# A change to a kernel

A Trainium2 kernel in raw Bass. Each change is traced through the code before it is run; then its result is given, and at the end why.

## The inputs

From the reference program:

~~~python
D_MODEL = 1024
BATCH = 1
SEQ = 256
DEPTH = 2
DEC_BATCH = 1
DEC_SEQ = 256
PAST_LEN = 128
CHUNK = 128
A_GROUPS = 8
A_WIDTH = D_MODEL
A_GROUP_DIM = A_WIDTH // A_GROUPS
B_HEADS = 8
B_HEAD_DIM = D_MODEL // (2 * B_HEADS)
B_WIDTH = B_HEADS * 2 * B_HEAD_DIM
Q_BLOCK = 128
ATTN_SCALE = B_HEAD_DIM ** -0.5
N_BUCKETS = 32
MAX_DIST = 128
D_FF = 2816
CONV_W = 3
EPS = 1e-6
SPLITS = (A_WIDTH, 2 * A_WIDTH, 2 * A_WIDTH + B_WIDTH, 2 * A_WIDTH + 2 * B_WIDTH,
          2 * A_WIDTH + 3 * B_WIDTH, 2 * A_WIDTH + 3 * B_WIDTH + D_MODEL)
IN_COLS = 2 * A_WIDTH + 3 * B_WIDTH + 2 * D_MODEL
kernel_name = "hybrid_sgu_diffattn_encoder"
_drawn_inputs = setup_inputs
def setup_inputs(seed: int = 0) -> dict:
    key = jax.random.key(seed)
    ks = jax.random.split(key, 20)
    f32 = jnp.float32
    nrm = lambda k, shape, scale: jax.random.normal(k, shape, f32) * scale
    return {
        "x_prompt": nrm(ks[0], (BATCH, SEQ, D_MODEL), 1.0),
        "x_sample": nrm(ks[1], (DEC_BATCH, DEC_SEQ, D_MODEL), 1.0),
        "rel_bias": nrm(ks[2], (N_BUCKETS, B_HEADS), 0.5),
        "g_mix": 1.0 + nrm(ks[3], (DEPTH, D_MODEL), 0.02),
        "w_in": nrm(ks[4], (DEPTH, D_MODEL, IN_COLS), D_MODEL ** -0.5),
        "sgu_g": 1.0 + nrm(ks[5], (DEPTH, A_WIDTH), 0.02),
        "sgu_w": nrm(ks[6], (DEPTH, A_GROUPS, CHUNK, CHUNK), 0.5 * CHUNK ** -0.5),
        "sgu_b": 1.0 + nrm(ks[7], (DEPTH, A_GROUPS, CHUNK), 0.1),
        "lam_qk": nrm(ks[8], (DEPTH, 4, B_HEAD_DIM), 0.1),
        "sub_g": 1.0 + nrm(ks[9], (DEPTH, 2 * B_HEAD_DIM), 0.02),
        "w_br": nrm(ks[10], (DEPTH, 2, A_WIDTH, D_MODEL), A_WIDTH ** -0.5),
        "w_out": nrm(ks[11], (DEPTH, D_MODEL, D_MODEL), D_MODEL ** -0.5),
        "g_ffn": 1.0 + nrm(ks[12], (DEPTH, D_MODEL), 0.02),
        "w_up": nrm(ks[13], (DEPTH, D_MODEL, 2 * D_FF), D_MODEL ** -0.5),
        "conv_w": nrm(ks[14], (DEPTH, CONV_W, 2 * D_FF), CONV_W ** -0.5),
        "conv_b": nrm(ks[15], (DEPTH, 2 * D_FF), 0.02),
        "w_down": nrm(ks[16], (DEPTH, D_FF, D_MODEL), D_FF ** -0.5),
        "g_final": 1.0 + nrm(ks[17], (D_MODEL,), 0.02),
    }
def setup_inputs(seed=0):
    import zlib
    import numpy as np
    out = dict(_drawn_inputs(seed))
    spreads = {}
    factors = {'sgu_g': 8.0, 'sub_g': 5.281, 'g_ffn': 3.088, 'conv_b': 2.908, 'g_final': 2.869}
    for name, (base, spread) in spreads.items():
        noise = np.random.default_rng([zlib.crc32(name.encode()), seed]).standard_normal(out[name].shape)
        drawn = base * np.exp(spread * noise) if base else spread * noise
        out[name] = __import__('jax').numpy.asarray(drawn.astype(out[name].dtype))
    for name, factor in factors.items():
        out[name] = (out[name] * factor).astype(out[name].dtype)
    return out
~~~

## The kernel

This version passes the check below. Parts that the changes do not touch are left out, as marked.

~~~python
import math
import numpy as np
import concourse.bass as bass
from concourse import mybir
F32 = mybir.dt.float32
F32R = mybir.dt.float32r
ALU = mybir.AluOpType
ACT = mybir.ActivationFunctionType
AX = mybir.AxisListType
P = 128
D_MODEL = 1024
KT = D_MODEL // P
SEQ = 256
REQS = 2
N = REQS * SEQ
TOK = N // P
DEPTH = 2
HEADS = 8
GROUPS = 8
D_FF = 2816
FT = D_FF // P
CONV_W = 3
EPS = 1e-6
N_BUCKETS = 32
MAX_DIST = 128
ATTN_SCALE = 64 ** -0.5
CW = 256
PAIRS = D_MODEL // CW
FSLOT = D_FF // CW
DCH = [(0, 8), (8, 7), (15, 7)]
COL_U, COL_VA, COL_Q, COL_K, COL_VB, COL_GA, COL_GB = (D_MODEL * i for i in range(7))
S_R = 0
S_U = S_R + 4 * PAIRS
S_M1 = S_U + PAIRS
S_M2 = S_M1 + 2 * PAIRS
S_O = S_M2 + 2 * PAIRS
S_F = S_O + PAIRS
S_D = S_F + 2 * FSLOT
SLOTS = S_D + 3 * PAIRS
HALVES = 2 * SLOTS
EVACS = 2 * S_D + 2 * PAIRS
UNITS = 4 * HEADS
assert SLOTS % 2 == 0
def kd(s):
    s %= SLOTS
    return KD_BESIDE if 4 <= s < S_M1 else KD_FIRST if s < 4 else KD_REST
KD_FIRST, KD_BESIDE, KD_REST = 4, 1, 3
C_CONV = 0
C_NEXT = 4 * 2 * FT
C_FFN = C_NEXT + KT
C_FIRST = C_FFN + KT
C_SUB = C_FIRST + KT
C_ONE = C_SUB + 1
C_LAM = C_ONE + 1
C_SUBS = C_LAM + 1
NPAR = C_SUBS + 1
ROWS2 = C_ONE - P
def lam_init(layer):
    return 0.8 - 0.6 * math.exp(-0.3 * layer)
def bucket_onehot():
    f = np.float32
    half = N_BUCKETS // 2
    exact = half // 2
    rel = np.arange(-(SEQ - 1), SEQ)
    dist = np.abs(rel)
    big = exact + (np.log(np.maximum(dist, 1).astype(f) / f(exact)) / f(math.log(MAX_DIST / exact))
                   * f(half - exact)).astype(np.int32)
    bucket = np.where(rel > 0, half, 0) + np.where(dist < exact, dist, np.minimum(big, half - 1))
    return (bucket[None, :] == np.arange(N_BUCKETS)[:, None]).astype(f)
def encoder_kernel(nc, x_prompt, x_sample, rel_bias, g_mix, w_in, sgu_g, sgu_w, sgu_b, lam_qk, sub_g,
                   w_br, w_out, g_ffn, w_up, conv_w, conv_b, w_down, g_final, y_prompt, y_sample):
    onehot = nc.inline_tensor(bucket_onehot(), "bucket_onehot")
    x_spill = nc.dram_tensor("x_spill", [P, KT, N], F32, kind="Internal")
    bias_rows = nc.dram_tensor("bias_rows", [HEADS, P, 2 * SEQ], F32, kind="Internal")
    KB = 1024
    first_byte = -(-nc.sbuf_base // 64) * 64
    def sb(name, at_kb, shape, dt=F32):
        return nc.alloc_sbuf_tensor_at(name, shape, dt, offset=first_byte + int(at_kb * KB))
# ... lines 79 to 85 left out
    def small(name, shape):
        t = nc.alloc_sbuf_tensor_at(name, shape, F32, offset=first_byte + small_at[0])
        small_at[0] += -(-4 * math.prod(shape[1:]) // 32) * 32
        assert small_at[0] <= 87 * KB
        return t
# ... lines 91 to 96 left out
    eps = small("eps", [P, 1])
    neg_max = [small(f"neg_max{i}", [P, 2]) for i in range(2)]
    exp_sum = [small(f"exp_sum{i}", [P, 2]) for i in range(2)]
    map_wt = [small(f"map_wt{i}", [P, 2]) for i in range(2)]
    va_sq = small("va_sq", [P, TOK, PAIRS])
    va_rms = small("va_rms", [P, TOK])
    conv_par = small("conv_par", [P, 4, 2, 2])
    lam_s = small("lam_s", [P, DEPTH, 2])
    lam_e = small("lam_e", [P, DEPTH, 2])
    va = sb("va", 87, [P, PAIRS, TOK, CW])
    half_m = sb("half_m", 87, [P, KT, N])
    yb_hi = sb("yb_hi", 103, [P, HEADS, N], F32R)
    yb_lo = sb("yb_lo", 119, [P, HEADS, N], F32R)
    m_hi = sb("m_hi", 103, [P, KT, N], F32R)
    m_lo = sb("m_lo", 119, [P, KT, N], F32R)
    q_st = [sb(f"q_st{i}", kb, [P, 2, N], F32R) for i, kb in enumerate((163, 131, 151))]
    k_hi = [sb(f"k_hi{i}", kb, [P, 2, N], F32R) for i, kb in enumerate((195, 135, 155))]
    k_lo = [sb(f"k_lo{i}", kb, [P, 2, N], F32R) for i, kb in enumerate((199, 139, 159))]
    qk_f32 = [sb(f"qk_f32_{i}", 115 + 2 * i, [P, N]) for i in range(2)]
    v_tok = [sb(f"v_tok{i}", 143 + 4 * i, [P, TOK, CW]) for i in range(2)]
    x_res = sb("x_res", 135, [P, KT, N])
    u_t = sb("u_t", 151, [P, KT, N])
    bias_t = sb("bias_t", 167, [P, HEADS, 3 * P])
    logit = [sb(f"logit{i}", 179 + 2 * i, [P, 2, SEQ]) for i in range(2)]
    attn = [sb(f"attn{i}", 183 + i, [P, SEQ]) for i in range(2)]
    attn_t = [sb(f"attn_t{i}", 185 + 2 * i, [P, 2, SEQ]) for i in range(2)]
    head_o = sb("head_o", 189, [P, N])
    head_sq = sb("head_sq", 191, [P, N])
    head_rms = sb("head_rms", 193, [P, N])
    sgu_raw = sb("sgu_raw", 167, [P, GROUPS, P])
    sgu_t = sb("sgu_t", 203, [P, GROUPS, P])
    gain_b = sb("gain_b", 135, [P, D_MODEL])
    sbias_b = sb("sbias_b", 139, [P, GROUPS, P])
# ... lines 130 to 138 left out
    g_hi = sb("g_hi", 87, [P, FT, N], F32R)
    g_lo = sb("g_lo", 151, [P, FT, N], F32R)
    up = [sb(f"up{i}", 131 + 2 * i, [P, REQS, SEQ]) for i in range(2)]
    conv = [sb(f"conv{i}", 195 + 2 * i, [P, REQS, SEQ]) for i in range(2)]
    act = [sb(f"act{i}", 199 + 2 * i, [P, REQS, SEQ]) for i in range(2)]
    gated = [sb(f"gated{i}", 203 + 2 * i, [P, N]) for i in range(2)]
    x_tok = sb("x_tok", 103, [P, TOK, D_MODEL])
    par_rows = sb("par_rows", 151, [P, DEPTH, 2, P])
    lam_in = sb("lam_in", 153, [P, DEPTH, 4, 64])
    lam_pr = sb("lam_pr", 155, [P, DEPTH, 2, 64])
    buckets = sb("buckets", 157, [N_BUCKETS, 2 * SEQ - 1])
    table = sb("table", 159, [N_BUCKETS, HEADS])
    bias_v = sb("bias_v", 187, [HEADS, 2 * SEQ])
    gain_fin = sb("gain_fin", 199, [P, D_MODEL])
    y_tok = sb("y_tok", 151, [P, TOK, D_MODEL])
    bank = [nc.alloc_psum_tensor(f"bank{i}", [P, 512], F32) for i in range(8)]
    PAR_BANK = 4
    LOGIT, TRANS, HEAD = 4, 6, 7
    def f32(ap):
        return ap.bitcast(F32)
    sem = nc.alloc_semaphore
    ident_ok = sem("ident_ok")
    consts = sem("consts")
    raw_in = [sem(f"raw_in{i}") for i in range(2)]
    hi_split = sem("hi_split")
    lo_vector = sem("lo_vector")
    lo_pool = sem("lo_pool")
    proj_done = sem("proj_done")
    evacuated = sem("evacuated")
    xg_hi_ok, xg_lo_ok = sem("xg_hi_ok"), sem("xg_lo_ok")
    sq_ok = sem("sq_ok")
    sum_ok = sem("sum_ok")
    ss_done = sem("ss_done")
    log_ok, rms_ok = sem("log_ok"), sem("rms_ok")
    rms_t, rms_col_ok = sem("rms_t"), sem("rms_col_ok")
    par_ok = sem("par_ok")
    qk_hi_ok = sem("qk_hi_ok")
    qk_lo_vector = sem("qk_lo_vector")
    k_lo_pool = sem("k_lo_pool")
    spilled, reloaded = sem("spilled"), sem("reloaded")
    bias_in, sguw_in, sgu_in = sem("bias_in"), sem("sguw_in"), sem("sgu_in")
    sguw_t, sguw_ok = sem("sguw_t"), sem("sguw_ok")
    qk_done, biased, max_ok, exp_ok = sem("qk_done"), sem("biased"), sem("max_ok"), sem("exp_ok")
    recip_ok, wt_ok, map1_ok, attn_ok = sem("recip_ok"), sem("wt_ok"), sem("map1_ok"), sem("attn_ok")
    trans_done, attn_t_ok, pv_done = sem("trans_done"), sem("attn_t_ok"), sem("pv_done")
    head_o_ok, head_sq_ok, head_ss = sem("head_o_ok"), sem("head_sq_ok"), sem("head_ss")
    head_ln_ok, head_rms_ok, head_y_ok = sem("head_ln_ok"), sem("head_rms_ok"), sem("head_y_ok")
    yb_hi_ok, yb_lo_ok = sem("yb_hi_ok"), sem("yb_lo_ok")
    va_sq_ok, va_sum_ok, va_ln_ok, va_rms_ok = sem("va_sq_ok"), sem("va_sum_ok"), sem("va_ln_ok"), sem("va_rms_ok")
    va_n_ok, mixed, mix_b_ok, mix_y_ok = sem("va_n_ok"), sem("mixed"), sem("mix_b_ok"), sem("mix_y_ok")
    ya_hi_ok, ya_lo_ok = sem("ya_hi_ok"), sem("ya_lo_ok")
    gate_ok, merged_ok, m_hi_ok, m_lo_ok = sem("gate_ok"), sem("merged_ok"), sem("m_hi_ok"), sem("m_lo_ok")
    conv_par_ok, conv1_ok, conv0_ok, conv2_ok = sem("conv_par_ok"), sem("conv1_ok"), sem("conv0_ok"), sem("conv2_ok")
    act_ok, gated_ok, g_hi_ok, g_lo_ok = sem("act_ok"), sem("gated_ok"), sem("g_hi_ok"), sem("g_lo_ok")
# ... lines 193 to 198 left out
    Y_ORDER = range(TOK)
    Y_BANKS = (4, 5, 6, 0, 1)
    PAR_LOADS = 7
    SETUP_EVACS = KT
    def evac_n(l, e):
        return l * EVACS + (SETUP_EVACS + e + 1)
    def slot_evac(s, half):
        return 2 * s + half
    def down_evac(pair, half):
        return 2 * S_D + 2 * pair + half
    def proj_n(l, s, half, off=0):
        return l * HALVES + off + (2 * s + half + 1)
    def units(i):
        return i // 4, (i // 2) % 2, i % 2
# ... lines 213 to 215 left out
    def _(sp):
# ... lines 217 to 219 left out
        with sp.Fori(0, DEPTH) as l:
            def load(s, src, off=0, n=8):
                sp.wait_ge(lo_vector, l * SLOTS + off + (s + 1))
                sp.wait_ge(lo_pool, l * SLOTS + off + (s + 1))
                sp.dma_start(raw[s % 2][:, 0:n, :], src).then_inc(raw_in[s % 2], 16)
            def block_of(w, col, kt=(0, 8)):
                v = w[bass.ds(l, 1)].rearrange("a (t p) c -> p (a t) c", p=P)
                return v[:, kt[0]:kt[0] + kt[1], bass.ds(col, CW)]
# ... lines 228 to 247 left out
            sbias_row = sgu_b[bass.ds(l, 1)].rearrange("a g t -> (a g t)").partition_broadcast(P)
            sp.wait_ge(qk_done, l * UNITS + UNITS)
            sp.dma_start(gain_b[:, :], gain_row)\
              .then_inc(sgu_in, 16)
# ... lines 252 to 267 left out
            with sp.Fori(0, PAIRS // 2) as j:
                for n in range(2):
                    for c, kt in enumerate(DCH):
                        load(S_D + 3 * n + c, block_of(w_down, (2 * j + n) * CW, kt), off=6 * j, n=kt[1])
        sp.wait_ge(lo_vector, DEPTH * SLOTS + 1)
# ... lines 273 to 276 left out
        sp.wait_ge(spilled, 16 * DEPTH)
        for n, t in enumerate(Y_ORDER):
            sp.wait_ge(y_ok[n % 2], n // 2 + 1)
            y = (y_prompt, y_sample)[t // 2]
            sp.dma_start(y[0, (t % 2) * P:(t % 2 + 1) * P, :], y_tok[:, t, :]).then_inc(y_out, 16)
        sp.wait_ge(y_out, 16 * TOK)
    @block.gpsimd
    def _(pool):
        nc.gpsimd.memset(ident[:, :], 0.0).then_inc(ident_ok, 1)
        pool.wait_ge(ident_ok, 1)
        nc.gpsimd.affine_select(out=ident[:, :], in_=ident[:, :], compare_op=ALU.not_equal, fill=1.0, base=0,
                                pattern=[[-1, P]], channel_multiplier=1).then_inc(ident_ok, 1)
        nc.gpsimd.memset(junk[:, :], 0.0).then_inc(lo_pool, 2)
        def add_squares(norm):
            for m in range(1, KT):
                pool.wait_ge(sq_ok, norm * KT + (m + 1))
                if m == 1:
                    nc.gpsimd.tensor_tensor(sq_sum[:, :], sq[0][:, :], sq[1][:, :], ALU.add).then_inc(sum_ok, 1)
                else:
                    pool.wait_ge(sum_ok, norm * (KT - 1) + (m - 1))
                    nc.gpsimd.tensor_tensor(sq_sum[:, :], sq_sum[:, :], sq[m % 2][:, :], ALU.add)\
                      .then_inc(sum_ok, 1)
                yield m
        for m in add_squares(0):
            if m == 1:
                pool.wait_ge(hi_split, 2)
                nc.gpsimd.tensor_tensor(w_lo[0][:, kd(0):, :], raw[0][:, kd(0):, :], f32(w_hi[0][:, kd(0):, :]), ALU.subtract)\
                  .then_inc(lo_pool, 1)
        with pool.Fori(0, DEPTH) as l:
            def split(s, off=0, n=8):
                p_ = s % 2
                pool.wait_ge(hi_split, 2 * (l * SLOTS + off) + 2 * (s + 1))
                nc.gpsimd.tensor_tensor(w_lo[p_][:, kd(s):n, :], raw[p_][:, kd(s):n, :], f32(w_hi[p_][:, kd(s):n, :]),
                                        ALU.subtract).then_inc(lo_pool, 1)
            def k_parts(p, half):
                t, hi, lo = qk_f32[half], k_hi[(2 * p + half) % 3], k_lo[(2 * p + half) % 3]
                pool.wait_ge(qk_hi_ok, l * 16 + 4 * p + (half + 3))
                for m in range(2):
                    rows = slice(64 * m, 64 * m + 64)
                    nc.gpsimd.tensor_tensor(lo[rows, m, :], t[rows, :], f32(hi[rows, m, :]), ALU.subtract)\
                      .then_inc(k_lo_pool, 1)
                    pool.wait_ge(k_lo_pool, l * 16 + 4 * p + (2 * half + m + 1))
            split(1)
            for p in range(PAIRS):
                split(4 * p + 2)
                k_parts(p, 0)
                split(4 * p + 3)
                k_parts(p, 1)
                split(4 * p + 4)
                split(4 * p + 5)
            split(S_U + 2)
            split(S_U + 3)
            with pool.Fori(0, (S_O - S_M1) // 2) as t:
                for n in range(2):
                    split(S_M1 + n, off=2 * t)
            sums = add_squares(2 * l + 1)
            for n in range(PAIRS + 2):
                split(S_O + n)
                for _ in range((0, 0, 1, 2, 2, 2)[n]):
                    next(sums)
            with pool.Fori(1, FSLOT) as i:
                for n in range(2):
                    split(S_F + n, off=2 * i)
# ... lines 340 to 350 left out
    def _(sc):
        def norm_operands(norm, m, ready, scale, first=False):
            sc.wait_ge(evacuated, ready)
            nc.scalar.activation(xg_hi[:, m, :], x_res[:, m, :], ACT.Identity, scale=scale).then_inc(xg_hi_ok, 1)
            if m >= 2:
                sc.wait_ge(sum_ok, norm * (KT - 1) + max(1, m - 2))
            elif not first:
                sc.wait_ge(sum_ok, norm * (KT - 1))
            nc.scalar.activation(sq[m % 2][:, :], x_res[:, m, :], ACT.Square).then_inc(sq_ok, 1)
        def split_slot(l, s, off=0, n=8, free=True):
            sc.wait_ge(raw_in[s % 2], (l * SLOTS + off) * 8 + 16 * (s // 2 + 1))
            if free:
                sc.wait_ge(proj_done, proj_n(l, s - 2, 1, 2 * off))
            nc.scalar.activation(w_hi[s % 2][:, 0:kd(s), :], raw[s % 2][:, 0:kd(s), :], ACT.Copy).then_inc(hi_split, 1)
            nc.scalar.activation(w_hi[s % 2][:, kd(s):n, :], raw[s % 2][:, kd(s):n, :], ACT.Copy).then_inc(hi_split, 1)
        def norm_rms(norm):
            sc.wait_ge(ss_done, norm + 1)
            nc.scalar.activation(ln_buf[:, :], bank[HEAD][:, :], ACT.Ln, scale=1.0 / D_MODEL, bias=eps[:, :])\
              .then_inc(log_ok, 1)
            sc.wait_ge(log_ok, norm + 1)
            nc.scalar.activation(rms[:, :], ln_buf[:, :], ACT.Exp, scale=-0.5).then_inc(rms_ok, 1)
        for l in range(DEPTH):
            cw = conv_w[l].rearrange("j (t p) -> (j t) p", p=P)
            nxt = g_mix[l + 1] if l + 1 < DEPTH else g_final
            rows = [(cw, CONV_W * 2 * FT), (conv_b[l].rearrange("(t p) -> t p", p=P), 2 * FT),
                    (nxt.rearrange("(t p) -> t p", p=P), KT), (g_ffn[l].rearrange("(t p) -> t p", p=P), KT),
                    (g_mix[l].rearrange("(t p) -> t p", p=P), KT), (sub_g[l:l + 1, :], 1)]
            at = 0
            for src, n in rows:
                done = 0
                while done < n:
# ... lines 382 to 397 left out
        nc.scalar.activation(lam_e[:, :, :], lam_s[:, :, :], ACT.Exp).then_inc(lam_e_ok, 1)
        sc.wait_ge(setup_c, 2 * DEPTH + 1)
        nc.scalar.dma_start(bias_rows.ap()[:, :, 0:2 * SEQ - 1],
                            bias_v[:, 0:2 * SEQ - 1].unsqueeze(1).to_broadcast([HEADS, P, 2 * SEQ - 1]))\
          .then_inc(bias_out, 16)
        with sc.Fori(0, DEPTH) as l:
            def split(s, off=0, n=8, free=True):
                split_slot(l, s, off, n, free)
            def qk_hi(p, o):
                h, t = 2 * p + o % 2, qk_f32[o % 2]
                sc.wait_ge(evacuated, evac_n(l, slot_evac(S_R + 4 * p + o // 2, o % 2)))
                if h >= 3:
                    sc.wait_ge(qk_done, l * UNITS + 4 * (h - 2))
                if (p, o) == (0, 3):
                    sc.wait_ge(spilled, l * 16 + 16)
                for m in range(2):
                    rows, other = slice(64 * m, 64 * m + 64), slice(64 - 64 * m, 128 - 64 * m)
                    dst = (q_st if o < 2 else k_hi)[h % 3]
                    last = nc.scalar.activation(dst[rows, m, :], t[rows, :], ACT.Copy)
                    if o >= 2:
                        last = nc.scalar.activation(dst[other, m, :], t[rows, :], ACT.Copy)
                last.then_inc(qk_hi_ok, 1)
            def exps(r, i):
                a = 8 * r + i
                sc.wait_ge(max_ok, l * UNITS + a + 1)
                for m in range(2):
                    nc.scalar.activation(logit[i % 2][:, m, :], logit[i % 2][:, m, :], ACT.Exp,
                                         bias=neg_max[i % 2][:, m:m + 1],
                                         accum_out=exp_sum[i % 2][:, m:m + 1]).then_inc(exp_ok, 1)
            def turned(r, i):
                a, j, (_h, _r, qt) = 8 * r + i, i // 2, units(i)
                sc.wait_ge(trans_done, l * UNITS + a + 1)
                if 4 * r + j >= 2 and qt == 0:
                    sc.wait_ge(pv_done, l * 16 + 4 * r + j - 1)
                nc.scalar.activation(attn_t[j % 2][:, :, qt * P:(qt + 1) * P],
                                     bank[TRANS][:, 0:2 * P].rearrange("p (k q) -> p k q", k=2), ACT.Copy)\
                  .then_inc(attn_t_ok, 1)
            def head_out(h):
                if h:
                    sc.wait_ge(yb_lo_ok, l * HEADS + h)
                sc.wait_ge(pv_done, l * 16 + 2 * h + 2)
                nc.scalar.activation(head_o[:, :], bank[HEAD][:, :], ACT.Copy).then_inc(head_o_ok, 1)
                sc.wait_ge(head_o_ok, l * HEADS + h + 1)
                nc.scalar.activation(head_sq[:, :], head_o[:, :], ACT.Square).then_inc(head_sq_ok, 1)
            def head_norm(h):
                sc.wait_ge(head_ss, l * HEADS + h + 1)
                nc.scalar.activation(head_rms[:, :], bank[HEAD][:, :], ACT.Ln, scale=1.0 / P, bias=eps[:, :])\
                  .then_inc(head_ln_ok, 1)
                sc.wait_ge(head_ln_ok, l * HEADS + h + 1)
                nc.scalar.activation(head_rms[:, :], head_rms[:, :], ACT.Exp, scale=-0.5).then_inc(head_rms_ok, 1)
            def head_hi(h):
                sc.wait_ge(head_y_ok, l * HEADS + h + 1)
                nc.scalar.activation(yb_hi[:, h, :], head_o[:, :], ACT.Copy).then_inc(yb_hi_ok, 1)
            def va_squares(p, half):
                sc.wait_ge(evacuated, evac_n(l, slot_evac(S_R + 4 * p + 3, half)))
                for t in (2 * half, 2 * half + 1):
                    n = 4 * p + t
                    if n:
                        sc.wait_ge(va_sq_ok, l * 16 + n)
                    nc.scalar.activation(junk[:, :], va[:, p, t, :], ACT.Square,
                                         accum_out=va_sq[:, t, p:p + 1]).then_inc(va_sq_ok, 1)
            def attention_window(r, i):
                if r and i < 2:
                    turned(r - 1, 6 + i)
                if i >= 2:
# ... lines 463 to 513 left out
            def sigmoid(s, off, half):
                sc.wait_ge(evacuated, evac_n(l, slot_evac(s, half)) + 2 * off)
                nc.scalar.activation(gate[half][:, :], gate[half][:, :], ACT.Sigmoid).then_inc(gate_ok, 1)
            def gating_hi(j, half):
                sc.wait_ge(mix_y_ok, l * 8 + j * 2 + (half + 1))
                nc.scalar.activation(ya_hi[:, bass.ds(2 * j + half, 1), :].rearrange("p a n -> p (a n)"),
                                     mix[half][:, :], ACT.Copy).then_inc(ya_hi_ok, 1)
            split(S_M1 + 1)
            turned(PAIRS - 1, 6)
# ... lines 523 to 539 left out
            with sc.Fori(0, PAIRS) as j:
# ... lines 541 to 544 left out
                for half in range(2):
                    sc.wait_ge(merged_ok, l * 8 + j * 2 + (half + 1))
                    nc.scalar.activation(m_hi[:, bass.ds(2 * j + half, 1), :].rearrange("p a n -> p (a n)"),
                                         merged[half][:, :], ACT.Copy).then_inc(m_hi_ok, 1)
            for n in range(PAIRS):
                split(S_O + n + 1)
# ... lines 551 to 553 left out
            def conv_centre(ab, i, half):
                sc.wait_ge(evacuated, evac_n(l, slot_evac(S_F + ab, half)) + 4 * i)
                if (ab, half) == (0, 0):
                    sc.wait_ge(conv_par_ok, l * FSLOT + i + 1)
                nc.scalar.activation(conv[half][:, :, :], up[half][:, :, :], ACT.Identity,
                                     bias=conv_par[:, 3, ab, half:half + 1],
                                     scale=conv_par[:, 1, ab, half:half + 1]).then_inc(conv1_ok, 1)
# ... lines 561 to 576 left out
            def gated_hi(i, half):
                sc.wait_ge(gated_ok, (l * FSLOT + i) * 2 + (half + 1))
                nc.scalar.activation(g_hi[:, bass.ds(2 * i + half, 1), :].rearrange("p a n -> p (a n)")
                                     if not isinstance(i, int) else g_hi[:, 2 * i + half, :],
                                     gated[half][:, :], ACT.Copy).then_inc(g_hi_ok, 1)
            mlp(0, first=True)
            with sc.Fori(1, FSLOT) as i:
# ... lines 584 to 599 left out
        for t in Y_ORDER[1::2]:
            nc.scalar.activation(y_tok[:, t, :], y_tok[:, t, :], ACT.Copy, scale=rms_col[:, t:t + 1]).then_inc(y_ok[1], 1)
    @block.vector
    def _(ve):
# ... lines 604 to 606 left out
        def take_parameters(l):
            for b in range(2):
                ve.wait_ge(par_t, 2 * l + b + 1)
                n = P if b == 0 else ROWS2
                nc.vector.tensor_copy(par_all[:, l, b * P:b * P + n], bank[PAR_BANK + 2 * (l % 2) + b][:, 0:n])\
                  .then_inc(setup_c, 1)
        take_parameters(0)
        def split_x(norm, m, ready, gain):
            ve.wait_ge(evacuated, ready)
            ve.wait_ge(xg_hi_ok, norm * KT + (m + 1))
            nc.vector.scalar_tensor_tensor(xg_lo[:, m, :], x_res[:, m, :], gain, f32(xg_hi[:, m, :]),
                                           ALU.mult, ALU.subtract).then_inc(xg_lo_ok, 1)
        def copy_x(m):
            ve.wait_ge(setup_t, m + 1)
            nc.vector.tensor_copy(x_res[:, m, :], bank[m % 4][:, :]).then_inc(evacuated, 1)
        copy_x(0)
        for m in range(KT):
# ... lines 624 to 628 left out
            if m == 1:
                ve.wait_ge(hi_split, 1)
                nc.vector.tensor_tensor(w_lo[0][:, 0:kd(0), :], raw[0][:, 0:kd(0), :], f32(w_hi[0][:, 0:kd(0), :]),
                                        ALU.subtract).then_inc(lo_vector, 1)
        for l in range(1, DEPTH):
            take_parameters(l)
# ... lines 635 to 642 left out
        for l in range(DEPTH):
            nc.vector.tensor_tensor(lam_s[:, l, 0:1], lam_e[:, l, 1:2], lam_e[:, l, 0:1], ALU.subtract)\
              .then_inc(lam_ok, 1)
        ve.wait_ge(lam_ok, DEPTH)
# ... lines 647 to 653 left out
        ve.wait_ge(setup_t, KT + 1)
        nc.vector.tensor_copy(bias_v[:, 0:2 * SEQ - 1], bank[4][0:HEADS, 0:2 * SEQ - 1]).then_inc(setup_c, 1)
        ve.wait_ge(lam_ok, 3 * DEPTH)
        with ve.Fori(0, DEPTH) as l:
            par_of_l = par_all[:, bass.ds(l, 1), :].rearrange("p a c -> p (a c)")
            ve.wait_ge(xg_lo_ok, l * 16 + 8)
            nc.vector.tensor_copy(par[:, :], par_of_l)\
              .then_inc(par_ok, 1)
            def split(s, off=0):
                p_ = s % 2
                ve.wait_ge(hi_split, 2 * (l * SLOTS + off) + (2 * s + 1))
                nc.vector.tensor_tensor(w_lo[p_][:, 0:kd(s), :], raw[p_][:, 0:kd(s), :], f32(w_hi[p_][:, 0:kd(s), :]),
                                        ALU.subtract).then_inc(lo_vector, 1)
            def qk_lo(p, o):
                h, t = 2 * p + o % 2, qk_f32[o % 2]
                hi, lo = ((q_st, q_st) if o < 2 else (k_hi, k_lo))
                ve.wait_ge(qk_hi_ok, l * 16 + 4 * p + (o + 1))
                for m in range(2):
                    rows, other = slice(64 * m, 64 * m + 64), slice(64 - 64 * m, 128 - 64 * m)
                    last = nc.vector.tensor_tensor(lo[h % 3][other, m, :], t[rows, :], f32(hi[h % 3][rows, m, :]),
                                                   ALU.subtract)
                last.then_inc(qk_lo_vector, 1)
            def per_token(ap, t, n):
                return rms_col[:, t:t + 2].unsqueeze(2).to_broadcast([P, 2, n])
            def evac_round(p, n, half):
                s = S_R + 4 * p + n
                b = bank[2 * (s % 2) + half]
                ve.wait_ge(proj_done, proj_n(l, s, half))
                if n < 2:
                    if n == 0 and p == 0 and half == 0:
                        ve.wait_ge(rms_ok, 2 * l + 1)
                    if n or p:
                        ve.wait_ge(qk_lo_vector, l * 16 + 4 * p + (2 * n + half - 1))
                    if n == 0 and p:
                        ve.wait_ge(k_lo_pool, l * 16 + 4 * p + (2 * half - 2))
                    nc.vector.tensor_tensor(qk_f32[half][:, :], b[:, :], rms[:, :], ALU.mult).then_inc(evacuated, 1)
                else:
                    t = 2 * half
                    if n == 2 and p == 0 and half == 0:
                        ve.wait_ge(rms_col_ok, l + 1)
                        ve.wait_ge(spilled, l * 16 + 16)
                    if n == 2 and p >= 2 and half == 0:
                        ve.wait_ge(pv_done, l * 16 + 4 * (p - 1))
                    dst = v_tok[p % 2][:, t:t + 2, :] if n == 2 else va[:, p, t:t + 2, :]
                    nc.vector.tensor_tensor(dst, b[:, :].rearrange("p (t c) -> p t c", t=2),
                                            per_token(rms_col, t, CW), ALU.mult).then_inc(evacuated, 1)
            def softmax_in(r, i):
                a, (hh, _r, qt) = 8 * r + i, units(i)
                if a == 0:
                    ve.wait_ge(bias_in, l * 16 + 16)
                ve.wait_ge(qk_done, l * UNITS + a + 1)
                head = 2 * r + hh
                rel = bias_t[:, head:head + 1, P - qt * P:P - qt * P + SEQ].to_broadcast([P, 2, SEQ])
                nc.vector.scalar_tensor_tensor(
                    logit[i % 2][:, :, :], bank[LOGIT + i % 2][:, :].rearrange("p (m k) -> p m k", m=2),
                    ATTN_SCALE, rel, ALU.mult, ALU.add).then_inc(biased, 1)
                ve.wait_ge(biased, l * UNITS + a + 1)
                nc.vector.tensor_reduce(neg_max[i % 2][:, :], logit[i % 2][:, :, :], AX.X, ALU.max, negate=True)\
                  .then_inc(max_ok, 1)
            def softmax_out(r, i):
                a = 8 * r + i
                ve.wait_ge(exp_ok, l * 2 * UNITS + 2 * a + 2)
                nc.vector.reciprocal(map_wt[i % 2][:, :], exp_sum[i % 2][:, :]).then_inc(recip_ok, 1)
                ve.wait_ge(recip_ok, l * UNITS + a + 1)
                nc.vector.tensor_tensor(map_wt[i % 2][:, :], map_wt[i % 2][:, :], par[:, C_ONE:C_LAM + 1], ALU.mult)\
                  .then_inc(wt_ok, 1)
                ve.wait_ge(wt_ok, l * UNITS + a + 1)
                if a >= 2:
                    ve.wait_ge(trans_done, l * UNITS + a - 1)
                nc.vector.tensor_scalar(attn[i % 2][:, :], logit[i % 2][:, 1, :], map_wt[i % 2][:, 1:2], None,
                                        ALU.mult).then_inc(map1_ok, 1)
                ve.wait_ge(map1_ok, l * UNITS + a + 1)
                nc.vector.scalar_tensor_tensor(attn[i % 2][:, :], logit[i % 2][:, 0, :], map_wt[i % 2][:, 0:1],
                                               attn[i % 2][:, :], ALU.mult, ALU.add).then_inc(attn_ok, 1)
            def head_y_(h):
                if h:
                    ve.wait_ge(yb_lo_ok, l * HEADS + h)
                ve.wait_ge(head_rms_ok, l * HEADS + h + 1)
                nc.vector.scalar_tensor_tensor(head_o[:, :], head_o[:, :], par[:, C_SUBS:C_SUBS + 1],
                                               head_rms[:, :], ALU.mult, ALU.mult).then_inc(head_y_ok, 1)
            def head_lo(h):
                ve.wait_ge(yb_hi_ok, l * HEADS + h + 1)
                nc.vector.tensor_tensor(yb_lo[:, h, :], head_o[:, :], f32(yb_hi[:, h, :]), ALU.subtract)\
                  .then_inc(yb_lo_ok, 1)
            ve.wait_ge(par_ok, l + 1)
# ... lines 739 to 781 left out
                def tile(t, half):
                    return t[:, bass.ds(2 * j + half, 1), :].rearrange("p a n -> p (a n)")
# ... lines 784 to 823 left out
                def tile(t, half):
                    return t[:, bass.ds(2 * j + half, 1), :].rearrange("p a n -> p (a n)")
# ... lines 826 to 853 left out
            def mlp(i):
# ... lines 855 to 859 left out
                def count(ab, half):
                    return (l * FSLOT + i) * 4 + 2 * ab + half + 1
                def evacuate(ab, half):
                    if ab:
                        ve.wait_ge(conv2_ok, count(ab, half) - 2)
                    ve.wait_ge(proj_done, proj_n(l, S_F + ab, half, 4 * i))
                    nc.vector.tensor_tensor(up[half][:, :, :].rearrange("p r n -> p (r n)"), bank[2 * ab + half][:, :],
                                            rms[:, :], ALU.mult).then_inc(evacuated, 1)
                def convolve(ab, half):
                    c, u, k = conv[half], up[half], count(ab, half)
                    ve.wait_ge(conv1_ok, k)
                    nc.vector.scalar_tensor_tensor(c[:, :, 1:SEQ], u[:, :, 0:SEQ - 1], conv_par[:, 0, ab, half:half + 1],
                                                   c[:, :, 1:SEQ], ALU.mult, ALU.add).then_inc(conv0_ok, 1)
                    ve.wait_ge(conv0_ok, k)
                    nc.vector.scalar_tensor_tensor(c[:, :, 0:SEQ - 1], u[:, :, 1:SEQ], conv_par[:, 2, ab, half:half + 1],
                                                   c[:, :, 0:SEQ - 1], ALU.mult, ALU.add).then_inc(conv2_ok, 1)
                    if ab:
                        ve.wait_ge(conv2_ok, k)
# ... lines 878 to 897 left out
            def gated_lo(i, half):
                def tile(t):
                    return t[:, 2 * i + half, :] if isinstance(i, int) else \
                        t[:, bass.ds(2 * i + half, 1), :].rearrange("p a n -> p (a n)")
                ve.wait_ge(g_hi_ok, (l * FSLOT + i) * 2 + (half + 1))
                nc.vector.tensor_tensor(tile(g_lo), gated[half][:, :], f32(tile(g_hi)), ALU.subtract)\
                  .then_inc(g_lo_ok, 1)
# ... lines 905 to 931 left out
    def _(pe):
        pe.wait_ge(ident_ok, 2)
        pe.wait_ge(consts, 2)
        def turn_parameters(l):
            pe.wait_ge(par_in[l], 16 * PAR_LOADS)
            for b in range(2):
                n = P if b == 0 else ROWS2
                nc.tensor.transpose(bank[PAR_BANK + 2 * (l % 2) + b][:, 0:n], par_rows[0:n, l, b, :], ident[0:n, 0:n])\
                  .then_inc(par_t, 1)
        turn_parameters(0)
        pe.wait_ge(x_in, 32)
        for m in range(KT):
            if m >= 4:
                pe.wait_ge(evacuated, m - 3)
            for t in range(TOK):
                last = nc.tensor.transpose(bank[m % 4][:, t * P:(t + 1) * P], x_tok[:, t, m * P:(m + 1) * P], ident[:, :])
            last.then_inc(setup_t, 1)
        for l in range(1, DEPTH):
            if l >= 2:
# ... lines 951 to 956 left out
        with pe.Fori(0, DEPTH) as l:
            def split_ready(s, off=0):
                pe.wait_ge(lo_vector, l * SLOTS + off + (s + 3))
            def split_ready_rest(s, off=0):
                pe.wait_ge(lo_pool, l * SLOTS + off + (s + 3))
            def product(out, s, half, x_hi, x_lo, kt, k0=0, first=True, last=True, before_k=None, k_pool=None):
                cols, w = slice(half * P, (half + 1) * P), s % 2
                for k in range(kt):
                    if k == kd(s) and k_pool is not None:
                        k_pool()
                    if before_k is not None:
                        before_k(k)
                    a = k0 + k
                    nc.tensor.matmul(out, w_hi[w][:, k, cols], x_hi[:, a, :], start=first and k == 0, stop=False)
                    nc.tensor.matmul(out, w_hi[w][:, k, cols], x_lo[:, a, :], start=False, stop=False)
                    mm = nc.tensor.matmul(out, w_lo[w][:, k, cols], x_hi[:, a, :], start=False,
                                          stop=last and k == kt - 1)
                return mm
            def bank_free(s, half, off=0):
                if s >= 2:
                    pe.wait_ge(evacuated, evac_n(l, slot_evac(s - 2, half)) + 2 * off)
                else:
                    pe.wait_ge(evacuated, evac_n(l, 2 * s + half - 4))
            def feature_half(s, half, x_hi, x_lo, off=0, before_k=None):
                w = s % 2
                if half == 0:
                    split_ready(s, off)
                bank_free(s, half, off)
                product(bank[2 * w + half][:, :], s, half, x_hi, x_lo, KT, before_k=before_k,
                        k_pool=(lambda: split_ready_rest(s, off)) if half == 0 else None).then_inc(proj_done, 1)
            def token_half(s, half):
                w = s % 2
# ... lines 989 to 991 left out
                for a in range(2):
                    t = slice((2 * half + a) * P, (2 * half + a + 1) * P)
                    out = bank[2 * w + half][:, a * CW:(a + 1) * CW]
                    for k in range(KT):
                        if k == kd(s) and half == 0 and a == 0:
                            split_ready_rest(s)
                        nc.tensor.matmul(out, xg_hi[:, k, t], w_hi[w][:, k, :], start=k == 0, stop=False)
                        nc.tensor.matmul(out, xg_lo[:, k, t], w_hi[w][:, k, :], start=False, stop=False)
                        mm = nc.tensor.matmul(out, xg_hi[:, k, t], w_lo[w][:, k, :], start=False, stop=k == KT - 1)
                mm.then_inc(proj_done, 1)
            def sum_partitions(norm):
                pe.wait_ge(sum_ok, (norm + 1) * (KT - 1))
                nc.tensor.matmul(bank[HEAD][:, :], ones[:, :], sq_sum[:, :], start=True, stop=True).then_inc(ss_done, 1)
            def logits(r, i):
                a, (hh, req, qt) = 8 * r + i, units(i)
                h = (2 * r + hh) % 3
                if i == 0:
                    pe.wait_ge(qk_lo_vector, l * 16 + 4 * r + 4)
                    pe.wait_ge(k_lo_pool, l * 16 + 4 * r + 4)
                    if r == 0:
                        pe.wait_ge(sguw_ok, l * 2 + 2)
                if a >= 2:
                    pe.wait_ge(biased, l * UNITS + a - 1)
                q0 = req * SEQ + qt * P
                for m in range(2):
                    for k_part in (k_hi, k_lo):
                        mm = nc.tensor.matmul(bank[LOGIT + i % 2][:, m * SEQ:(m + 1) * SEQ], q_st[h][:, m, q0:q0 + P],
                                              k_part[h][:, m, req * SEQ:(req + 1) * SEQ],
                                              start=k_part is k_hi, stop=k_part is k_lo)
                mm.then_inc(qk_done, 1)
            def turn(r, i):
                a = 8 * r + i
                pe.wait_ge(attn_ok, l * UNITS + a + 1)
                if a:
                    pe.wait_ge(attn_t_ok, l * UNITS + a)
                for kt in range(2):
                    mm = nc.tensor.transpose(bank[TRANS][:, kt * P:(kt + 1) * P], attn[i % 2][:, kt * P:(kt + 1) * P],
                                             ident[:, :])
                mm.then_inc(trans_done, 1)
            def values(r, j):
                hh, req, st, n = j // 2, j % 2, r % 2, 4 * r + j
                pe.wait_ge(attn_t_ok, l * UNITS + 2 * n + 2)
                if j == 0:
                    pe.wait_ge(evacuated, evac_n(l, slot_evac(S_R + 4 * r + 2, 1)))
                if req == 0 and n:
                    pe.wait_ge(head_ln_ok, l * HEADS + n // 2)
                for kt in range(2):
                    mm = nc.tensor.matmul(bank[HEAD][:, req * SEQ:(req + 1) * SEQ],
                                          v_tok[st][:, 2 * req + kt, hh * P:(hh + 1) * P], attn_t[j % 2][:, kt, :],
                                          start=kt == 0, stop=kt == 1)
                mm.then_inc(pv_done, 1)
            def head_sum(h):
                pe.wait_ge(head_sq_ok, l * HEADS + h + 1)
                nc.tensor.matmul(bank[HEAD][:, :], ones[:, :], head_sq[:, :], start=True, stop=True).then_inc(head_ss, 1)
            def x_ready(norm):
                return lambda k: pe.wait_ge(xg_lo_ok, norm * KT + (k + 1))
            for n in range(4):
                for half in range(2):
                    if n < 2:
                        feature_half(S_R + n, half, xg_hi, xg_lo,
                                     before_k=x_ready(2 * l) if n + half == 0 else None)
                    else:
                        token_half(S_R + n, half)
                    if n == 0 and half == 1:
                        pe.wait_ge(par_ok, l + 1)
                        sum_partitions(2 * l)
                    if n == 1 and half == 0:
                        pe.wait_ge(rms_ok, 2 * l + 1)
                        for t in range(TOK):
                            mm = nc.tensor.transpose(bank[HEAD][:, t * P:(t + 1) * P], rms[:, t * P:(t + 1) * P], ident[:, :])
                        mm.then_inc(rms_t, 1)
                    if n == 2 and half == 0:
                        pe.wait_ge(sguw_in, l * 16 + 16)
                        for g in range(GROUPS):
                            mm = nc.tensor.transpose(bank[LOGIT + g // 4][:, (g % 4) * P:(g % 4 + 1) * P], sgu_raw[:, g, :],
                                                     ident[:, :])
                            if g % 4 == 3:
                                mm.then_inc(sguw_t, 1)
            pe.wait_ge(rms_col_ok, l + 1)
            logits(0, 0)
# ... lines 1072 to 1096 left out
            def mixing(j):
                pe.wait_ge(va_n_ok, l * 16 + 4 * j + 4)
                for half in range(2):
                    for n in range(TOK):
                        mm = nc.tensor.matmul(bank[LOGIT + half][:, n * P:(n + 1) * P], va_n[:, n, half * P:(half + 1) * P],
                                              sgu_t[:, bass.ds(2 * j + half, 1), :].rearrange("p a t -> p (a t)"),
                                              start=True, stop=True)
                    mm.then_inc(mixed, 1)
            feature_half(S_M1, 0, xg_hi, xg_lo)
            turn(PAIRS - 1, 7)
# ... lines 1107 to 1125 left out
            for half in range(2):
                feature_half(S_O, half, m_hi, m_lo,
                             before_k=(lambda k: pe.wait_ge(m_lo_ok, l * 8 + (k + 1))) if half == 0 else None)
            for half in range(2):
                feature_half(S_O + 1, half, m_hi, m_lo)
# ... lines 1131 to 1158 left out
        for m in range(KT):
            if m == 6:
                pe.wait_ge(sum_ok, (2 * DEPTH + 1) * (KT - 1))
                for t in range(TOK):
                    mm = nc.tensor.matmul(bank[HEAD][:, t * P:(t + 1) * P], sq_sum[:, t * P:(t + 1) * P], ones[:, :],
                                          start=True, stop=True)
                mm.then_inc(ss_done, 1)
            pe.wait_ge(evacuated, SETUP_EVACS + (DEPTH - 1) * EVACS + down_evac(m // 2, m % 2) + 1)
            if m >= 5:
                pe.wait_ge(y_tok_ok, m - 4)
            for t in range(TOK):
                mm = nc.tensor.transpose(bank[Y_BANKS[m % 5]][:, t * P:(t + 1) * P], x_res[:, m, t * P:(t + 1) * P],
                                         ident[:, :])
            mm.then_inc(y_t, 1)
    block.__exit__(None, None, None)
_INS = ["x_prompt", "x_sample", "rel_bias", "g_mix", "w_in", "sgu_g", "sgu_w", "sgu_b", "lam_qk", "sub_g",
        "w_br", "w_out", "g_ffn", "w_up", "conv_w", "conv_b", "w_down", "g_final"]
_OUTS = [((1, SEQ, D_MODEL), "float32"), ((1, SEQ, D_MODEL), "float32")]
def kernel(**inputs):
# ... lines 1178 to 1181 left out
    for name in _INS:
        a = np.ascontiguousarray(inputs[name])
        arrays[f"in_{name}"] = a
        args.append(nc.dram_tensor(f"in_{name}", a.shape, mybir.dt.from_np(a.dtype), kind="ExternalInput").ap())
    for i, (shape, dtype) in enumerate(_OUTS):
        args.append(nc.dram_tensor(f"out_{i}", shape, mybir.dt.from_np(np.dtype(dtype)), kind="ExternalOutput").ap())
# ... lines 1188 to 1191 left out
~~~

## The check

Each version is built for the chip and then run in the instruction-level simulator with its race detector on. The run must end, and the outputs must be finite and agree with the reference within bounds. A version can fail by a data race, a semaphore race, a deadlock, NaN or inf, wrong values, a read of memory that it has not written, or a refusal by the build. The simulator fills memory that was never written with NaN and refuses most reads of bytes that still belong to an earlier tile.

## Change 1, to the kernel above

~~~diff
--- before.py
+++ after.py
@@ -109,9 +109,10 @@
     yb_lo = sb("yb_lo", 119, [P, HEADS, N], F32R)
     m_hi = sb("m_hi", 103, [P, KT, N], F32R)
     m_lo = sb("m_lo", 119, [P, KT, N], F32R)
-    q_st = [sb(f"q_st{i}", kb, [P, 2, N], F32R) for i, kb in enumerate((163, 131, 151))]
-    k_hi = [sb(f"k_hi{i}", kb, [P, 2, N], F32R) for i, kb in enumerate((195, 135, 155))]
-    k_lo = [sb(f"k_lo{i}", kb, [P, 2, N], F32R) for i, kb in enumerate((199, 139, 159))]
+    q_hi = [sb(f"q_hi{i}", kb, [P, N], F32R) for i, kb in enumerate((163, 131, 151))]
+    q_lo = [sb(f"q_lo{i}", kb, [P, N], F32R) for i, kb in enumerate((165, 133, 153))]
+    k_hi = [sb(f"k_hi{i}", kb, [P, N], F32R) for i, kb in enumerate((195, 135, 155))]
+    k_lo = [sb(f"k_lo{i}", kb, [P, N], F32R) for i, kb in enumerate((197, 137, 157))]
     qk_f32 = [sb(f"qk_f32_{i}", 115 + 2 * i, [P, N]) for i in range(2)]
     v_tok = [sb(f"v_tok{i}", 143 + 4 * i, [P, TOK, CW]) for i in range(2)]
     x_res = sb("x_res", 135, [P, KT, N])
@@ -151,7 +152,10 @@
     bias_v = sb("bias_v", 187, [HEADS, 2 * SEQ])
     gain_fin = sb("gain_fin", 199, [P, D_MODEL])
     y_tok = sb("y_tok", 151, [P, TOK, D_MODEL])
-    bank = [nc.alloc_psum_tensor(f"bank{i}", [P, 512], F32) for i in range(8)]
+    bank = [nc.alloc_psum_tensor(f"bank{i}", [P, 512], F32) for i in range(4)]
+    map_banks = nc.alloc_psum_tensor("map_banks", [P, 2, 512], F32)
+    bank += [map_banks[:, m, :] for m in range(2)]
+    bank += [nc.alloc_psum_tensor(f"bank{i}", [P, 512], F32) for i in (6, 7)]
     PAR_BANK = 4
     LOGIT, TRANS, HEAD = 4, 6, 7
     def f32(ap):
@@ -174,7 +178,6 @@
     par_ok = sem("par_ok")
     qk_hi_ok = sem("qk_hi_ok")
     qk_lo_vector = sem("qk_lo_vector")
-    k_lo_pool = sem("k_lo_pool")
     spilled, reloaded = sem("spilled"), sem("reloaded")
     bias_in, sguw_in, sgu_in = sem("bias_in"), sem("sguw_in"), sem("sgu_in")
     sguw_t, sguw_ok = sem("sguw_t"), sem("sguw_ok")
@@ -308,20 +311,10 @@
                 pool.wait_ge(hi_split, 2 * (l * SLOTS + off) + 2 * (s + 1))
                 nc.gpsimd.tensor_tensor(w_lo[p_][:, kd(s):n, :], raw[p_][:, kd(s):n, :], f32(w_hi[p_][:, kd(s):n, :]),
                                         ALU.subtract).then_inc(lo_pool, 1)
-            def k_parts(p, half):
-                t, hi, lo = qk_f32[half], k_hi[(2 * p + half) % 3], k_lo[(2 * p + half) % 3]
-                pool.wait_ge(qk_hi_ok, l * 16 + 4 * p + (half + 3))
-                for m in range(2):
-                    rows = slice(64 * m, 64 * m + 64)
-                    nc.gpsimd.tensor_tensor(lo[rows, m, :], t[rows, :], f32(hi[rows, m, :]), ALU.subtract)\
-                      .then_inc(k_lo_pool, 1)
-                    pool.wait_ge(k_lo_pool, l * 16 + 4 * p + (2 * half + m + 1))
             split(1)
             for p in range(PAIRS):
                 split(4 * p + 2)
-                k_parts(p, 0)
                 split(4 * p + 3)
-                k_parts(p, 1)
                 split(4 * p + 4)
                 split(4 * p + 5)
             split(S_U + 2)
@@ -410,13 +403,8 @@
                     sc.wait_ge(qk_done, l * UNITS + 4 * (h - 2))
                 if (p, o) == (0, 3):
                     sc.wait_ge(spilled, l * 16 + 16)
-                for m in range(2):
-                    rows, other = slice(64 * m, 64 * m + 64), slice(64 - 64 * m, 128 - 64 * m)
-                    dst = (q_st if o < 2 else k_hi)[h % 3]
-                    last = nc.scalar.activation(dst[rows, m, :], t[rows, :], ACT.Copy)
-                    if o >= 2:
-                        last = nc.scalar.activation(dst[other, m, :], t[rows, :], ACT.Copy)
-                last.then_inc(qk_hi_ok, 1)
+                dst = (q_hi if o < 2 else k_hi)[h % 3]
+                nc.scalar.activation(dst[:, :], t[:, :], ACT.Copy).then_inc(qk_hi_ok, 1)
             def exps(r, i):
                 a = 8 * r + i
                 sc.wait_ge(max_ok, l * UNITS + a + 1)
@@ -666,13 +654,10 @@
                                         ALU.subtract).then_inc(lo_vector, 1)
             def qk_lo(p, o):
                 h, t = 2 * p + o % 2, qk_f32[o % 2]
-                hi, lo = ((q_st, q_st) if o < 2 else (k_hi, k_lo))
+                hi, lo = ((q_hi, q_lo) if o < 2 else (k_hi, k_lo))
                 ve.wait_ge(qk_hi_ok, l * 16 + 4 * p + (o + 1))
-                for m in range(2):
-                    rows, other = slice(64 * m, 64 * m + 64), slice(64 - 64 * m, 128 - 64 * m)
-                    last = nc.vector.tensor_tensor(lo[h % 3][other, m, :], t[rows, :], f32(hi[h % 3][rows, m, :]),
-                                                   ALU.subtract)
-                last.then_inc(qk_lo_vector, 1)
+                nc.vector.tensor_tensor(lo[h % 3][:, :], t[:, :], f32(hi[h % 3][:, :]), ALU.subtract)\
+                  .then_inc(qk_lo_vector, 1)
             def per_token(ap, t, n):
                 return rms_col[:, t:t + 2].unsqueeze(2).to_broadcast([P, 2, n])
             def evac_round(p, n, half):
@@ -684,8 +669,6 @@
                         ve.wait_ge(rms_ok, 2 * l + 1)
                     if n or p:
                         ve.wait_ge(qk_lo_vector, l * 16 + 4 * p + (2 * n + half - 1))
-                    if n == 0 and p:
-                        ve.wait_ge(k_lo_pool, l * 16 + 4 * p + (2 * half - 2))
                     nc.vector.tensor_tensor(qk_f32[half][:, :], b[:, :], rms[:, :], ALU.mult).then_inc(evacuated, 1)
                 else:
                     t = 2 * half
@@ -705,7 +688,7 @@
                 head = 2 * r + hh
                 rel = bias_t[:, head:head + 1, P - qt * P:P - qt * P + SEQ].to_broadcast([P, 2, SEQ])
                 nc.vector.scalar_tensor_tensor(
-                    logit[i % 2][:, :, :], bank[LOGIT + i % 2][:, :].rearrange("p (m k) -> p m k", m=2),
+                    logit[i % 2][:, :, :], map_banks[:, :, (i % 2) * SEQ:(i % 2 + 1) * SEQ],
                     ATTN_SCALE, rel, ALU.mult, ALU.add).then_inc(biased, 1)
                 ve.wait_ge(biased, l * UNITS + a + 1)
                 nc.vector.tensor_reduce(neg_max[i % 2][:, :], logit[i % 2][:, :, :], AX.X, ALU.max, negate=True)\
@@ -1007,17 +990,17 @@
                 h = (2 * r + hh) % 3
                 if i == 0:
                     pe.wait_ge(qk_lo_vector, l * 16 + 4 * r + 4)
-                    pe.wait_ge(k_lo_pool, l * 16 + 4 * r + 4)
                     if r == 0:
                         pe.wait_ge(sguw_ok, l * 2 + 2)
                 if a >= 2:
                     pe.wait_ge(biased, l * UNITS + a - 1)
                 q0 = req * SEQ + qt * P
-                for m in range(2):
-                    for k_part in (k_hi, k_lo):
-                        mm = nc.tensor.matmul(bank[LOGIT + i % 2][:, m * SEQ:(m + 1) * SEQ], q_st[h][:, m, q0:q0 + P],
-                                              k_part[h][:, m, req * SEQ:(req + 1) * SEQ],
-                                              start=k_part is k_hi, stop=k_part is k_lo)
+                for n, (q_part, k_part) in enumerate(((q_hi, k_hi), (q_lo, k_hi), (q_hi, k_lo))):
+                    for m in range(2):
+                        rows = slice(64 * m, 64 * m + 64)
+                        mm = nc.tensor.matmul(map_banks[:, m, (i % 2) * SEQ:(i % 2 + 1) * SEQ],
+                                              q_part[h][rows, q0:q0 + P], k_part[h][rows, req * SEQ:(req + 1) * SEQ],
+                                              start=n == 0, stop=n == 2)
                 mm.then_inc(qk_done, 1)
             def turn(r, i):
                 a = 8 * r + i
~~~

### Trace

1. Hunks in order.
- Hunk 1: `q_st`, `k_hi`, `k_lo` of shape [P, 2, N] become `q_hi`, `q_lo`, `k_hi`, `k_lo` of shape [P, N], 2 KiB each, `q_lo` and `k_lo` at new offsets.
- Hunk 2: banks 4 and 5 become the two halves of one PSUM tensor `map_banks` [P, 2, 512].
- Hunk 3: semaphore `k_lo_pool` is removed.
- Hunk 4: GpSimd `k_parts` and its calls are removed.
- Hunk 5: `qk_hi` is one full-tile Copy into `q_hi` or `k_hi`.
- Hunk 6: `qk_lo` is one full-tile subtract into `q_lo` or `k_lo`.
- Hunk 7: the `k_lo_pool` wait in `evac_round` is removed.
- Hunk 8: `softmax_in` reads `map_banks[:, :, (i % 2) * SEQ:(i % 2 + 1) * SEQ]`.
- Hunk 9: `logits` loses its `k_lo_pool` wait and issues six K=64 matmuls into `map_banks[:, m, ...]`.

2. SBUF placement. N = 512 fp32 values, so each tile is 2 KiB.
- Slot 0: q 163–167, k 195–199. Slot 1: q 131–135, k 135–139. Slot 2: q 151–155, k 155–159.
- Old ranges: `q_st` 163–167, 131–135, 151–155; `k_hi` 195–199, 135–139, 155–159.
- Every new tile lies inside bytes that the old tiles held, and no two new tiles overlap.
- Does slot 1 of k overwrite `x_res` (135–151) early? `k_hi[1]` at 135 is first written at (p, o) = (0, 3), h = 1, behind `sc.wait_ge(spilled, l * 16 + 16)`. `k_lo[1]` at 137 is written by `qk_lo(0, 3)` after `qk_hi_ok >= 4`, hence after that same wait. `q_lo[1]` at 133–135 ends below `x_res`. The spill wait covers both.

3. Writers before readers, and reuse of slots.
- `qk_hi(p, o)` writes all 128 partitions and increments `qk_hi_ok` once; `qk_lo(p, o)` waits `l * 16 + 4 * p + (o + 1)` and increments `qk_lo_vector` once. Counts stay 16 per layer.
- `logits(r, 0)` waits `qk_lo_vector >= l*16 + 4r + 4`: values 4, 8, 16 for r = 0, 1, 3 in layer 0. All four tiles of both heads are complete by then.
- Reuse: head 3 takes slot 0 after `qk_done >= 4 * (3 - 2) = 4`, the four units of head 0. Head 7 takes slot 1 after 20, the end of head 4 (units 16–19). The lo writes follow through `qk_hi_ok`, so the chain holds.

4. Waits removed with `k_parts`.
- GpSimd waited on `qk_hi_ok` and on its own `k_lo_pool`; its remaining `split` waits on `hi_split` and touches only weight buffers.
- The `evac_round` wait kept the rewrite of `qk_f32[half]` away from GpSimd's read. The readers are now ScalarE and VectorE only. For p = 1, n = 0, half = 0 the wait is `qk_lo_vector >= 4 - 1 = 3`, which is `qk_lo(0, 2)`, the last reader of `qk_f32[0]`, itself behind `qk_hi(0, 2)`. For half = 1 the value is 4, `qk_lo(0, 3)`. That line closes the hazard.
- The three printed uses of `k_lo_pool` are all deleted by the diff.

5. Arithmetic and operands of the new matmuls.
- Map m uses rows 64m..64m+63 of q and k: hi·hi + lo·hi + hi·lo. The old stacked form also summed lo·lo. That term is a product of two residuals, and `product` leaves out the matching term as well, so only a second-order quantity is lost.
- `lhsT` is [64, 128], `rhs` is [64, 256], both starting at partition 0 (m = 0) or 64 (m = 1). The Trainium skill page "TensorE: Matmul & The Clock Gate" states that the row position follows the operands' start partition, at 0/32/64/96; both match. Output is 128 partitions by 256 columns, inside one bank.
- m = 0 and m = 1 are different row tiles, which must not write one bank together. m = 0 goes to bank 4, m = 1 to bank 5, so each row tile has its own bank.
- Written-bits: each bank gets `start=True` at n = 0, then two accumulations. The start of unit a clears bits over the whole bank, but the group of unit a−1 has issued its last matmul earlier in program order, and data is not cleared. Values survive.
- `qk_lo` now has both inputs and the output starting at partition 0, all in SBUF: legal for VectorE.

6. Allocation order of PSUM. Four banks, then the 4 KiB `map_banks`, then banks 6 and 7: 8 banks, 16 KiB per partition. Printed users such as `bank[LOGIT + half][:, n * P:(n + 1) * P]` and `bank[4][0:HEADS, ...]` index a [P, 512] view and reach the same bytes. The read in `softmax_in` steps 512 elements inside a 1024-element row, which stays in the partition.

7. Bank ownership between `logits` and `softmax_in`.
- Before: unit a wrote `bank[LOGIT + i % 2]` and VectorE read that one bank. Even units used bank 4, odd units bank 5.
- After: every unit writes both banks, columns 0–255 for even i and 256–511 for odd i; every `softmax_in` reads both banks on all 128 partitions.
- The guard is unchanged: `if a >= 2: pe.wait_ge(biased, l * UNITS + a - 1)`. `softmax_in` of unit a raises `biased` to a + 1, so the wait is met once unit a−2 has been read.
- a = 0: PE writes columns 0–255 of banks 4 and 5, `qk_done` = 1. VectorE waits `qk_done >= 1` and reads them.
- a = 1: no `biased` wait. PE writes columns 256–511 of banks 4 and 5 while the read of unit 0 may be running.
- a = 2: waits `biased >= 1`, the read of unit 0 only; the read of unit 1 (needs `qk_done >= 2`) is free to overlap.
- a = 17: waits 16, read of unit 15; unit 16 unordered. a = 31: waits 30, read of unit 29; unit 30 unordered.
- Do disjoint columns make this safe? The Trainium skill page "PSUM — Partial Sum Buffer" states that two engines on one bank and quadrant collide whether they touch the same bytes or disjoint columns, and that the guard has to go by bank. Here a TensorE write and a VectorE read share banks 4 and 5 on all four quadrants.
- Does another printed wait order `logits(a+1)` after `softmax_in(a)`? `turn(a)` waits `attn_ok >= a + 1`, which implies the read of unit a, but it only helps if `turn(a)` precedes `logits(a+1)` in the PE stream for every a. The PE call order after `logits(0, 0)` is left out. The printed wait in `logits` allows one unit of overlap, and it no longer separates the banks.

8. Remaining places. ScalarE's `exps` works on `logit` in SBUF and is untouched. The `sgu_raw` transposes into banks 4 and 5 are separated from `logits(0, 0)` by `pe.wait_ge(sguw_ok, l * 2 + 2)`, which is kept. No wait is added, so no new cycle arises.

9. Weighing. SBUF placement, semaphore counts, arithmetic and operand legality close on printed lines. The open fault is step 7: the matmuls of unit a+1 write banks 4 and 5 with no printed order against VectorE's read of unit a from the same banks, first at `logits(0, 1)` against `softmax_in(0, 0)` in layer 0. The forecast is a PSUM bank conflict reported as a data race; the doubt is whether the omitted call order happens to serialise the units.

Verdict before the run: it fails with a data race (chance of passing: 14 in 100).

### Result

The version failed with a data race.

~~~text
PsumBankConflict: PSUM bank conflict (core 0): DVE READ(map_banks) and the earlier PE WRITE(map_banks) both use PSUM bank 4, partitions 0-31, and nothing orders them: the earlier instruction is PE instruction #349 and engine DVE is only synchronized with PE instructions through #344.
Prior Instruction I-4542 :  PE Matmult out=[dt.float32@map_banks_set+256:[[1024, 128], [1, 256]]] in=[dt.float32r@k_lo0_91_set:[[512, 64], [1, 256]], dt.float32r@q_hi0_82_set+128:[[512, 64], [1, 128]]] start_tensor_calc=False stop_tensor_calc=True tile_size=(64, 128) tile_position=(0, 0) 
Current Instruction I-2457 : DVE TensorScalarPtr wait:S[qk_done]>=R[DVE_tmp_2454] out=[dt.float32@logit0_101_set:[[512, 128], [1, 512]]] in=[dt.float32@map_banks_set:[[1024, 128], [512, 2], [1, 256]], 0.125, dt.float32@bias_t_100_set+128:[[3072, 128], [0, 2], [1, 256]]] op0=AluOpType.mult reverse0=False op1=AluOpType.add reverse1=False apply_transpose=False is_tensor_scalar_addr=False is_scalar_tensor_tensor=True is_tensor_tensor_scan=False negate_second_output=False  update:S[biased]++1
~~~

## Trying a fix

Step 7 found it. Prior I-4542, writing from column 256 with q_hi0 at +128, is logits(0, 1); current I-2457 is softmax_in(0, 0), ordered only through PE #344. Bank ownership per unit has to return, with each unit's two row tiles ordered inside its bank.

~~~diff
--- before.py
+++ after.py
@@ -179,4 +179,5 @@
     qk_hi_ok = sem("qk_hi_ok")
     qk_lo_vector = sem("qk_lo_vector")
+    map0_done = sem("map0_done")
     spilled, reloaded = sem("spilled"), sem("reloaded")
     bias_in, sguw_in, sgu_in = sem("bias_in"), sem("sguw_in"), sem("sgu_in")
@@ -689,5 +690,5 @@
                 rel = bias_t[:, head:head + 1, P - qt * P:P - qt * P + SEQ].to_broadcast([P, 2, SEQ])
                 nc.vector.scalar_tensor_tensor(
-                    logit[i % 2][:, :, :], map_banks[:, :, (i % 2) * SEQ:(i % 2 + 1) * SEQ],
+                    logit[i % 2][:, :, :], map_banks[:, i % 2, :].rearrange("p (m k) -> p m k", m=2),
                     ATTN_SCALE, rel, ALU.mult, ALU.add).then_inc(biased, 1)
                 ve.wait_ge(biased, l * UNITS + a + 1)
@@ -996,10 +997,13 @@
                     pe.wait_ge(biased, l * UNITS + a - 1)
                 q0 = req * SEQ + qt * P
-                for n, (q_part, k_part) in enumerate(((q_hi, k_hi), (q_lo, k_hi), (q_hi, k_lo))):
-                    for m in range(2):
-                        rows = slice(64 * m, 64 * m + 64)
-                        mm = nc.tensor.matmul(map_banks[:, m, (i % 2) * SEQ:(i % 2 + 1) * SEQ],
+                for m in range(2):
+                    rows = slice(64 * m, 64 * m + 64)
+                    for n, (q_part, k_part) in enumerate(((q_hi, k_hi), (q_lo, k_hi), (q_hi, k_lo))):
+                        mm = nc.tensor.matmul(map_banks[:, i % 2, m * SEQ:(m + 1) * SEQ],
                                               q_part[h][rows, q0:q0 + P], k_part[h][rows, req * SEQ:(req + 1) * SEQ],
                                               start=n == 0, stop=n == 2)
+                    if m == 0:
+                        mm.then_inc(map0_done, 1)
+                        pe.wait_ge(map0_done, l * UNITS + a + 1)
                 mm.then_inc(qk_done, 1)
             def turn(r, i):
~~~

Even units use bank 4 and odd units bank 5 again, so the kept biased wait frees the right bank. The two row tiles share a bank, but map 1 waits for map 0's third matmul; its start clears bits, not data. PE waits only on an earlier matmul of its own, so no cycle arises, whereas waiting for biased one unit earlier could deadlock in left-out call orders. A second, hidden fault remains possible. Chance of passing: 87 in 100.

The patched version passed the check.

The run bears out that a bank per unit ends the reported conflict; `map0_done` plays no part in that pair, and orders the two row tiles that now share a bank. The patched version was not run on a chip. It is a cure: the kept `biased` wait frees the bank. Given up are a bank for each map and any overlap of the two row tiles' matmuls within a unit. Bank ownership per unit did not strictly have to return: a `biased` wait that covers the read of unit a−1 would order the reported pair too. The deadlock feared under that wait rests on left-out call orders.

## Why change 1 failed

The Trainium skill page "PSUM — Partial Sum Buffer" states the rule that decides the case: two engines on one bank and quadrant collide even at disjoint columns, raising an error, and colliding reads mostly return wrong data. A chip would therefore be harmed whenever the two overlap. Before the change `bank[LOGIT + i % 2]` put neighbouring units in different banks, so a wait that covered only unit a−2 sufficed.

The trace in hindsight. Step 7 decided it. Steps 7 and 9 left open whether the left-out PE call order serialises the units; the message shows that it does not for the reported pair. The patched version keeps the SBUF offsets, the removed `k_lo_pool` waits and the three-term product without lo·lo, so the placement of step 2, the order in steps 3 and 4 and the arithmetic of step 5 hold in the simulator. Step 4 miscounts: besides the declaration, four printed lines use `k_lo_pool`, one increment and three waits, and the diff deletes them all. Step 5's separate bank for each row tile is replaced by the wait on `map0_done`.

To carry over. When a change alters which PSUM banks a double-buffered TensorE output occupies, recheck the producer's wait by bank and quadrant: alternating column halves of one bank on the same partitions do not separate a TensorE write from a VectorE or ScalarE access, so either some wait must cover the previous unit's access or neighbouring units must keep to separate banks or quadrants, and matmuls of different row tiles that write one bank and quadrant must be kept from overlapping.
